# A change to a kernel

A Trainium2 kernel in Tile. Each change is traced through the code before it is run; then its result is given, and at the end why.

## The inputs

From the reference program:

~~~python
D_MODEL = 1024
BATCH = 1
SEQ = 512
DEPTH = 2
N_MIXERS = 4
D_FF = 2816
EPS = 1e-6
S5_GROUP = 16
S5_GROUPS = D_MODEL // S5_GROUP
S5_STATE = 64
DT_MIN = 1e-3
DT_MAX = 1e-1
CONV_W = 31
GM_CHUNK = 128
GM_E = 2 * D_MODEL
GM_HEADS = 8
HEAD_DIM = 64
AT_HEADS = D_MODEL // HEAD_DIM
PATTERNS = ((128, 1), (512, 4), (2048, 16))
N_PATTERNS = len(PATTERNS)
BLOCK = 128
NUM_BUCKETS = 32
MAX_DISTANCE = 2048
kernel_name = "hybrid_interleaved_s5_conv_gmlp_dilated_attn"
~~~

The reference program's inputs, by name, type and shape:

~~~text
x: float32 [1, 512, 1024]
norm_pre: float32 [2, 3, 1024]
norm_post: float32 [2, 3, 1024]
ffn_w1: float32 [2, 2, 1024, 2816]
ffn_w3: float32 [2, 2, 1024, 2816]
ffn_w2: float32 [2, 2, 2816, 1024]
rel_bias: float32 [32, 48]
s5_w_in: float32 [1, 1024, 1024]
s5_a_re: float32 [1, 64, 64]
s5_a_im: float32 [1, 64, 64]
s5_log_dt: float32 [1, 64]
s5_b_re: float32 [1, 64, 64, 16]
s5_b_im: float32 [1, 64, 64, 16]
s5_c_re: float32 [1, 64, 16, 64]
s5_c_im: float32 [1, 64, 16, 64]
s5_d: float32 [1, 1024]
s5_w_glu: float32 [1, 1024, 1024]
s5_b_glu: float32 [1, 1024]
s5_w_out: float32 [1, 1024, 1024]
cv_w_in: float32 [1, 1024, 2048]
cv_b_in: float32 [1, 2048]
cv_dw: float32 [1, 31, 1024]
cv_dw_b: float32 [1, 1024]
cv_ln_g: float32 [1, 1024]
cv_ln_b: float32 [1, 1024]
cv_w_out: float32 [1, 1024, 1024]
cv_b_out: float32 [1, 1024]
gm_w_in: float32 [0, 1024, 4096]
gm_b_in: float32 [0, 4096]
gm_ln_g: float32 [0, 2048]
gm_ln_b: float32 [0, 2048]
gm_w_s: float32 [0, 8, 128, 128]
gm_b_s: float32 [0, 8, 128]
gm_w_out: float32 [0, 2048, 1024]
gm_b_out: float32 [0, 1024]
at_w_qkv: float32 [0, 1024, 9216]
at_w_out: float32 [0, 1024, 1024]
~~~

## The kernel

This version passes the check below. Parts that the changes do not touch are left out, as marked.

~~~python
from contextlib import ExitStack
import concourse.bass as bass
import concourse.tile as tile
from concourse import mybir
from concourse._compat import with_exitstack
F32 = mybir.dt.float32
F32R = mybir.dt.float32r
AF = mybir.ActivationFunctionType
ALU = mybir.AluOpType
P = 128
T = 512
NK = 8
NF = 22
EPS_SUM = 1024e-6
V_PRE, V_POST, V_BGLU, V_CBIN, V_DWB, V_LNG, V_LNB, V_CBOUT, V_DW = 0, 48, 96, 104, 120, 128, 136, 144, 152
CONV_W = 31
ND = 9
C_TAPS = (31, 0, 21, None, None, None, 20, 17)
NL = 2
S5_ORDER = "ptskwdcgol"
C_DIAG = (0, 6)
BUD_D = (6, 7, 7, 18, 20, 21)
BUD_G = (6, 7, 7, 12, 13, 13)
FFN_AHEAD = 3
PACE_D = (5,) * 20
PACE_E = (2,) * 20
# ... lines 27 to 29 left out
def trunk(ctx: ExitStack, tc: tile.TileContext, h, plan):
    nc = tc.nc
    PE, ACT, DVE, POOL = nc.tensor, nc.scalar, nc.vector, nc.gpsimd
    ctx.enter_context(tc.manual_schedule())
    cpool = ctx.enter_context(tc.tile_pool(name="cpool", bufs=1))
    pages = ctx.enter_context(tc.tile_pool(name="pages", bufs=39))
    rawp = ctx.enter_context(tc.tile_pool(name="rawp", bufs=3))
    statp = ctx.enter_context(tc.tile_pool(name="statp", bufs=2))
    tmpp = ctx.enter_context(tc.tile_pool(name="tmpp", bufs=5))
    psp = ctx.enter_context(tc.tile_pool(name="psp", bufs=8, space=bass.MemoryType.PSUM))
    count = [0]
    def nm(s):
        count[0] += 1
        return f"{s}{count[0]}"
    def page(dt=F32R):
        return pages.tile([P, 2, T], dt, tag="pg", name=nm("pg"))
    def flat(v):
        return v.rearrange("p a b -> p (a b)")
    def tmp():
        return tmpp.tile([P, T], F32, tag="tmp", name=nm("tmp"))
    def psum():
        return psp.tile([P, T], F32, tag="ps", name=nm("ps"))
    x = cpool.tile([P, NK, T], F32, name="x")
    vec = cpool.tile([P, h["vec"].shape[1]], F32, name="vec")
    gsc = cpool.tile([P, 96], F32, name="gsc")
    ones = cpool.tile([P, P], F32, name="ones")
    eps = cpool.tile([P, 1], F32, name="eps")
    lng = cpool.tile([P, 8], F32, name="lng")
    units = [h[name][i] for name, i in plan["units"]]
    NU = len(units)
# ... lines 60 to 62 left out
    def w_dma(n):
        while ptr["dma"] <= min(n, NU - 1):
            r = rawp.tile([P, 1024], F32, tag="raw", name=nm("raw"))
            nc.sync.dma_start(out=r, in_=units[ptr["dma"]])
            raws[ptr["dma"]] = r
            ptr["dma"] += 1
    def want(n):
        while ptr["split"] <= min(n, NU - 1):
            u = ptr["split"]
            w_dma(u)
            r = raws.pop(u)
            hi, lo = page(), page()
            hv, lv = hi.rearrange("p a b -> p (a b)"), lo.rearrange("p a b -> p (a b)")
            ACT.copy(hv, r)
            lo_engine[0].tensor_tensor(lv, r, hv.bitcast(F32), op=ALU.subtract)
            halves[u] = tuple(v.rearrange("p (k m) -> p k m", m=P) for v in (hv, lv))
            ptr["split"] += 1
            w_dma(u + 3)
    def mm3(out, u, s, xh, xl, start, stop):
        hi, lo = halves[u]
        PE.matmul(out, lhsT=hi[:, s, :], rhs=xh, start=start, stop=False)
        PE.matmul(out, lhsT=hi[:, s, :], rhs=xl, start=False, stop=False)
        PE.matmul(out, lhsT=lo[:, s, :], rhs=xh, start=False, stop=stop)
    def stat(acc):
        ps = psum()
        PE.matmul(ps[:, : acc.shape[1]], lhsT=ones, rhs=acc, start=True, stop=True)
        return ps[:, : acc.shape[1]]
    def rsqrt_steps(ps, y):
        n = y.shape[1]
        y0, u = tmp()[:, :n], tmp()[:, :n]
        ACT.activation(y0, ps, AF.Abs_reciprocal_sqrt, bias=eps)
        return [
            lambda: DVE.scalar_tensor_tensor(u, y0, -0.5, y0, op0=ALU.mult, op1=ALU.mult),
            lambda: DVE.scalar_tensor_tensor(u, ps, EPS_SUM, u, op0=ALU.add, op1=ALU.mult),
            lambda: DVE.scalar_tensor_tensor(y, u, 1.5, y0, op0=ALU.add, op1=ALU.mult),
        ]
    def rsqrt(ps, y):
        for f in rsqrt_steps(ps, y):
            f()
    def stat_tile():
        return statp.tile([P, T], F32, tag="acc", name=nm("acc"))
    def y_tile():
        return statp.tile([P, T], F32, tag="y", name=nm("y"))
    bg = {q: [] for q in "DEKTQP"}
    def pump(q, n=1):
        while n and bg[q]:
            if next(bg[q][0], StopIteration) is StopIteration:
                bg[q].pop(0)
            else:
                n -= 1
    def flush():
        while any(bg.values()):
            for q in "DEQKTP":
                pump(q)
    FULL = slice(0, T)
    HALVES = (slice(0, T // 2), slice(T // 2, T))
    def split_hi(k, cs, xn, pre, acc2):
        ACT.activation(xn[k][:, 0, cs], x[:, k, cs], AF.Copy, scale=gsc[:, pre + k : pre + k + 1])
        if k == 0:
            ACT.activation(acc2[:, cs], x[:, k, cs], AF.Square)
        else:
            sq = tmp()
            ACT.activation(sq[:, cs], x[:, k, cs], AF.Square)
            POOL.tensor_tensor(acc2[:, cs], acc2[:, cs], sq[:, cs], op=ALU.add)
    def split_lo(k, cs, xn, pre):
        g = gsc[:, pre + k : pre + k + 1]
        DVE.scalar_tensor_tensor(
            xn[k][:, 1, cs], x[:, k, cs], g, xn[k][:, 0, cs].bitcast(F32), op0=ALU.mult, op1=ALU.subtract
        )
    def entry_step(k, cs, xn, u0, ps4, outs=range(4)):
        for j in outs:
            mm3(ps4[j][:, cs], u0 + j, k, xn[k][:, 0, cs], xn[k][:, 1, cs], k == 0, k == NK - 1)
    def start(pre):
        xn = [page() for _ in range(NK)]
        acc2 = stat_tile()
        ps4 = [psum() for _ in range(4)]
# ... lines 139 to 149 left out
    def entry_norm(e):
        ps = stat(e["acc2"])
        e["y"] = y_tile()
        rsqrt(ps, e["y"])
    def proj(u0, nk, rhs, post, nl, pre, xn, bias=None, lead=None):
        acc, acc2 = stat_tile(), stat_tile()
        hp = [page(F32) for _ in range(4)]
        hs = [hp[m // 2][:, m % 2, :] for m in range(NK)]
        un = u0 + nk
        def unit(m, k):
            return u0 + (m * nk + k) // 8, (m * nk + k) % 8
        def product(m, k, ps, cs):
            u, s = unit(m, k)
            mm3(ps, u, s, rhs[k][:, 0, cs], rhs[k][:, 1, cs], k == 0, k == nk - 1)
        def evac(m, ps, cs):
            plus(square(m, ps, cs), cs)
        def square(m, ps, cs):
            sq = tmp() if m else acc
            ACT.activation(sq[:, cs], ps, AF.Square, bias=0.0 if bias is None else bias[:, m : m + 1])
            return sq
        def plus(sq, cs):
            if sq is not acc:
                DVE.tensor_tensor(acc[:, cs], acc[:, cs], sq[:, cs], op=ALU.add)
        def copy(m, ps, cs):
            if bias is None:
                DVE.tensor_copy(hs[m][:, cs], ps)
            else:
                DVE.tensor_scalar(hs[m][:, cs], ps, bias[:, m : m + 1], None, op0=ALU.add)
        if lead is not None:
            want(unit(3, nk - 1)[0])
            ps4 = [psum() for _ in range(4)]
            for s in range(2 * nk + 2):
                ck = lead(s)
                if ck:
                    for m in range(4):
                        product(m, ck[1], ps4[m][:, ck[0]], ck[0])
            want(unit(4, nk - 1)[0])
            for m in range(4):
                evac(m, ps4[m], FULL)
                copy(m, ps4[m], FULL)
        pend = None
# ... lines 191 to 209 left out
        last = range(NK - nl, NK)
        A, B = HALVES
# ... lines 212 to 236 left out
        pb = psb[NK - 1]
        todo = [(cs, k) for cs in HALVES for k in range(NK)]
        ps4 = [psum() for _ in range(4)] if pre is not None else None
        ts = {}
        def scaled(cs, k):
            ts[cs.start, k] = t = tmp()
            DVE.tensor_tensor(t[:, cs], hs[k][:, cs], y[:, cs], op=ALU.mult)
        def added(cs, k):
            t = ts.pop((cs.start, k))
            DVE.scalar_tensor_tensor(
                x[:, k, cs], t[:, cs], gsc[:, post + k : post + k + 1], x[:, k, cs], op0=ALU.mult, op1=ALU.add
            )
            if pre is not None:
                split_hi(k, cs, xn, pre, acc2)
            else:
                (nc.sync, nc.scalar)[k % 2].dma_start(out=h["out"][:, k, cs], in_=x[:, k, cs])
        side = []
# ... lines 254 to 276 left out
        return {"xn": xn, "ps": ps4, "acc2": acc2, "u": un} if pre is not None else None
    def ffn(e, post, pre, new_xn=None):
        u0, xn = e["u"], e["xn"]
        g = []
        def evac(m, pa, pb):
            y = e["y"]
            a, b = tmp(), tmp()
            DVE.tensor_tensor(a, pa, y, op=ALU.mult)
            ACT.activation(a, a, AF.Silu)
            DVE.tensor_tensor(b, pb, y, op=ALU.mult)
            DVE.tensor_tensor(a, a, b, op=ALU.mult)
            t = page()
            ACT.copy(t[:, 0, :], a)
            DVE.tensor_tensor(t[:, 1, :], a, t[:, 0, :].bitcast(F32), op=ALU.subtract)
            g.append(t)
        pend = None
# ... lines 293 to 321 left out
    if any(k == "s5" for k, _ in plan["subs"]):
        drp = ctx.enter_context(tc.tile_pool(name="drp", bufs=1, space=bass.MemoryType.DRAM))
        tab_d = drp.tile([8, P, 3584], F32, name="tab_d")
        f_d = drp.tile([256, P], F32, name="f_d")
        u_d = drp.tile([8, P, T], F32, name="u_d")
        y_d = drp.tile([8, P, T], F32, name="y_d")
        m4 = cpool.tile([P, 32], F32, name="m4")
    def s5_params(tb, F):
# ... lines 330 to 336 left out
        def new():
            return free.pop()
        def tt(a, b, op, o=None):
            o = new() if o is None else o
            DVE.tensor_tensor(o, a, b, op=op)
            return o
        def ts(a, c, op, c2=None, op2=None, o=None):
            o = new() if o is None else o
            if op2 is None:
                DVE.tensor_scalar(o, a, c, None, op0=op)
            else:
                DVE.tensor_scalar(o, a, c, c2, op0=op, op1=op2)
            return o
        def stt(a, c, b, op, op2, o=None):
            o = new() if o is None else o
            DVE.scalar_tensor_tensor(o, a, c, b, op0=op, op1=op2)
            return o
        M, A, S = ALU.mult, ALU.add, ALU.subtract
        MAGIC = 12582912.0
        def rnd(v):
            ts(v, MAGIC, A, o=v)
            return ts(v, MAGIC, S, o=v)
        def give(*vs):
            free.extend(vs)
# ... lines 361 to 413 left out
        def cmul(a, b, o):
            t1, t2 = tt(a[0], b[0], M), tt(a[1], b[1], M)
            t3, t4 = tt(a[0], b[1], M), tt(a[1], b[0], M)
            tt(t1, t2, S, o=o[0])
            tt(t3, t4, A, o=o[1])
            give(t1, t2, t3, t4)
            return o
# ... lines 421 to 424 left out
        tt(dt, ai, M, o=v)
        cs, sn = new(), new()
# ... lines 427 to 442 left out
        tt(mag, cs, M, o=a1[0])
        tt(mag, sn, M, o=a1[1])
# ... lines 445 to 449 left out
        tt(mag, mag, M, o=mag)
        tt(mag, mag, M, o=m4)
# ... lines 452 to 454 left out
        tt(den, t2, A, o=den)
        DVE.reciprocal(den, den)
        f = (new(), new())
        tt(nr, ar, M, o=f[0])
# ... lines 459 to 461 left out
        tt(nr, ai, M, o=t2)
# ... lines 463 to 474 left out
        def turned():
            pst = [psum() for _ in range(2)]
            for a in range(2):
                PE.transpose(pst[a][:, :P], F[:, a * P : a * P + P], ident)
            bg["T"].append(store(pst))
            yield
        def store(pst):
            ft = tmp()[:, :256].rearrange("p (a c) -> p a c", a=2)
            for a in range(2):
                DVE.tensor_copy(ft[:, a, :], pst[a][:, :P])
            nc.sync.dma_start(out=f_d.rearrange("(a r) c -> r a c", a=2), in_=ft)
            yield
        bg["K"].append(turned())
    def s5_turn(tb):
        H = page(F32).rearrange("p r (q c) -> p r q c", c=16)
# ... lines 490 to 501 left out
        for i in range(8):
            E = page(F32).rearrange("p r (q c) -> p r q c", q=4)
# ... lines 504 to 516 left out
    def s5_in():
        M, A, S = ALU.mult, ALU.add, ALU.subtract
        def load(i):
            bt, fb = page(F32), page(F32)
            nc.sync.dma_start(out=flat(bt), in_=h["s5b"][i, :, :1024])
            for t in range(4):
                src = f_d[t * 64 + i * 8 : t * 64 + i * 8 + 8, :].rearrange("r c -> (r c)")
                nc.sync.dma_start(out=flat(fb)[32 * t : 32 * t + 32, :], in_=src.partition_broadcast(32))
            return bt, fb
# ... lines 526 to 538 left out
    def s5_ops(tb, F):
        M, A, S = ALU.mult, ALU.add, ALU.subtract
        Fv = F.rearrange("p (t i r q) -> p t i r q", t=4, i=8, r=2)
        quads = lambda z: z.rearrange("p (q k g) -> p q k g", q=4, k=4)
        def load(i):
            cb = page(F32)
            nc.sync.dma_start(out=flat(cb)[:, :640], in_=h["s5b"][i, :, 1024:])
            return flat(cb)[:, :640].rearrange("p (n q g) -> p n q g", n=5, q=4)
# ... lines 547 to 558 left out
        def toeplitz(i, v, bx, ps):
            mm = bx[:, 0, :]
            DVE.memset(mm, 0.0)
            mv, pv = quads(mm), quads(ps)
            for t in range(4):
                s = slice(32 * t, 32 * t + 32)
                DVE.tensor_copy(mv[s, :, t:4, :], pv[s, :, 0 : 4 - t, :])
                DVE.tensor_tensor(mv[s, :, t, :], mv[s, :, t, :], v[s, 4], op=A)
            nc.sync.dma_start(out=tab_d[i, :, 3072:3584], in_=mm)
            yield
# ... lines 569 to 608 left out
        def params():
            p0, p1 = (flat(page(F32)) for _ in range(2))
            F, tb = p0[:, 640:896], {}
            for j, n in enumerate(("ar", "ai", "nar", "nai")):
                tb[n] = p0[:, 160 * j : 160 * j + 160].rearrange("p (q k) -> p q k", k=5)
            for j, n in enumerate(("er", "ei")):
                tb[n] = p1[:, 224 * j : 224 * j + 224].rearrange("p (j q) -> p j q", j=7)
            tb["turn"] = lambda: bg["E"].append(s5_turn(tb))
            yield from s5_params(tb, F)
            bg["Q"].append(s5_ops(tb, F))
            bg["P"].append(s5_in())
        bg["D"].append(params())
    def s5(e, post, pre):
        u0, xn = e["u"], e["xn"]
        M, A, D = ALU.mult, ALU.add, ALU.subtract
# ... lines 624 to 626 left out
        def load(i, parts):
            if not 0 <= i <= 7:
                return
            for a in parts:
                v = page(F32)
                w = 512 if a == 3 else 1024
                nc.sync.dma_start(out=flat(v)[:, :w], in_=tab_d[i, :, 1024 * a : 1024 * a + w])
                tabs.setdefault(i, {})[a] = v.rearrange("p r (q s) -> p r q s", q=4)
        def stacked(d):
            return d.rearrange("(t f) (q c) -> (f q) t c", t=4, q=4)
        def stack(i):
            if i <= 7:
                u = tmp()
                DVE.tensor_tensor(u, banks.pop(i), e["y"], op=M)
                nc.sync.dma_start(out=stacked(u_d[i]), in_=quad(u))
        def unstack(i):
            if i <= 7:
                nc.sync.dma_start(out=tabs[i][3][:, 1].rearrange("p q c -> p (q c)"), in_=u_d[i])
        def inputs(i):
            p, mu = tabs[i][0], tabs[i][3]
            wk[i] = [quad(psum()) for _ in range(2)]
            for r, b in enumerate(wk[i]):
                for j in range(4):
                    PE.matmul(b[:, j, :], lhsT=p[:, r, j, :], rhs=mu[:, 1, j, :], start=True, stop=True)
        def decay(i):
            if i <= 7:
                cf[i] = stat_tile()
                ACT.copy(quad(cf[i])[:, :, 1:], m4[:, 4 * i : 4 * i + 4].unsqueeze(2).to_broadcast([P, 4, n]))
                POOL.memset(quad(cf[i])[:, :, 0:1], 0.0)
        def turn(i):
            b0, b1 = wk[i]
            c, s = tabs[i][2][:, 0], tabs[i][2][:, 1]
            X, Y = (page(F32).rearrange("p r (q c) -> p r q c", q=4) for _ in range(2))
            DVE.tensor_tensor(X[:, 0], b0, c, op=M)
            DVE.tensor_tensor(Y[:, 0], b1, s, op=M)
            POOL.tensor_tensor(X[:, 0], X[:, 0], Y[:, 0], op=A)
            DVE.tensor_tensor(X[:, 1], b1, c, op=M)
            DVE.tensor_tensor(Y[:, 1], b0, s, op=M)
            POOL.tensor_tensor(X[:, 1], X[:, 1], Y[:, 1], op=D)
            wk[i] = X, Y
        def scan(i):
            X, Y = wk[i]
            f = cf.pop(i)
            for r in range(2):
                DVE.tensor_tensor_scan(
                    Y[:, r].rearrange("p q c -> p (q c)"), f, X[:, r].rearrange("p q c -> p (q c)"), 0.0, op0=M, op1=A
                )
        def back(i):
            X, Y = wk[i]
            c, s = (tabs[i][2][:, r, :, :n] for r in range(2))
            S = st[i] = page(F32).rearrange("p r (q c) -> p r q c", q=4)
            POOL.memset(S[:, :, :, 0:1], 0.0)
            DVE.tensor_tensor(S[:, 1, :, 1:], Y[:, 0, :, :n], s, op=M)
            POOL.tensor_tensor(X[:, 1, :, :n], Y[:, 1, :, :n], s, op=M)
            POOL.tensor_tensor(Y[:, 1, :, :n], Y[:, 1, :, :n], c, op=M)
            DVE.tensor_tensor(X[:, 0, :, :n], Y[:, 0, :, :n], c, op=M)
            POOL.tensor_tensor(S[:, 1, :, 1:], S[:, 1, :, 1:], Y[:, 1, :, :n], op=A)
        def state(i):
            X, Y = wk.pop(i)
            DVE.tensor_tensor(st[i][:, 0, :, 1:], X[:, 0, :, :n], X[:, 1, :, :n], op=D)
        def outputs(i):
            q, mu = tabs[i][1], tabs[i][3]
            del tabs[i]
            S = st.pop(i)
# ... lines 691 to 697 left out
        def gelu(i, ps):
            ys[i] = tmp()
            ACT.activation(ys[i], ps, AF.Gelu_apprx_tanh)
        def y_out(i):
            if i >= 0:
                nc.sync.dma_start(out=y_d[i], in_=ys.pop(i))
        def y_in(i):
            if i >= 0:
                if i % 2 == 0:
                    yf[i], yf[i + 1] = (lambda v: (v[:, 0, :], v[:, 1, :]))(page(F32))
                nc.sync.dma_start(out=quad(yf[i]), in_=stacked(y_d[i]))
        def parts(i):
            if i >= 0:
                t = yhl[i] = page()
                ACT.copy(t[:, 0, :], yf[i])
                DVE.tensor_tensor(t[:, 1, :], yf[i], t[:, 0, :].bitcast(F32), op=D)
        banks = {j: e["ps"][j] for j in range(4)}
        cf = {}
        def win(j, norm=False):
            want(u0 + j)
            banks[j] = psum()
            for k in range(NK):
                mm3(banks[j], u0 + j, k, xn[k][:, 0, :], xn[k][:, 1, :], k == 0, k == NK - 1)
                if norm and k == 4:
                    entry_norm(e)
        g0 = u0 + 8
        def glu_step(j0, bank, k):
            if k >= 0:
                for j in range(4):
                    mm3(bank[j], g0 + j0 + j, k, yhl[k][:, 0, :], yhl[k][:, 1, :], k == 0, k == NK - 1)
# ... lines 728 to 798 left out
        h4.extend(psum() for _ in range(4))
# ... lines 800 to 813 left out
    if any(k == "conv" for k, _ in plan["subs"]):
        drc = ctx.enter_context(tc.tile_pool(name="drc", bufs=1, space=bass.MemoryType.DRAM))
        z_d = drc.tile([8, P, T], F32, name="z_d")
        c_d = drc.tile([8, P, T], F32, name="c_d")
    def conv(e, post, pre):
        u0, xn = e["u"], e["xn"]
        M, A, S = ALU.mult, ALU.add, ALU.subtract
        nat = lambda v: v.rearrange("p (c t) -> p t c", t=4)
        per = lambda v: v.rearrange("p (t c) -> p t c", t=4)
        quad = lambda v: v.rearrange("p (q c) -> p q c", q=4)
        cp = [page(F32) for _ in range(4)]
        cs = [cp[i // 2][:, i % 2, :] for i in range(NK)]
        nk = stat_tile()
        zs, ops = {}, {}
        queue = {"D": [], "G": []}
        fin = []
        def dw(i, w):
            return vec[:, V_DW + 31 * i + w : V_DW + 31 * i + w + 1]
        def gate(i, pa, pb):
            y = e["y"]
            a, b = tmp(), tmp()
            DVE.tensor_tensor(b, pb, y, op=M)
            ACT.activation(b, b, AF.Sigmoid, bias=vec[:, V_CBIN + 8 + i : V_CBIN + 9 + i])
            DVE.tensor_tensor(a, pa, y, op=M)
            bi = vec[:, V_CBIN + i : V_CBIN + i + 1]
            if C_TAPS[i] is None:
                DVE.scalar_tensor_tensor(a, a, bi, b, op0=A, op1=M)
                nc.sync.dma_start(out=z_d[i], in_=a)
                z = pages.tile([P, 4, P + 8], F32, tag="pg", name=nm("pg"))
                DVE.memset(z[:, :, 0:8], 0.0)
                src = z_d[i].rearrange("(q f) (t c) -> t f q c", q=4, t=4)
                for t in range(4):
                    nc.sync.dma_start(out=z[32 * t : 32 * t + 32, :, 8:], in_=src[t])
                zs[i] = z
                return
            z = flat(page(F32))
            DVE.memset(z[:, 0:32], 0.0)
            DVE.scalar_tensor_tensor(nat(z[:, 32:544]), per(a), bi, per(b), op0=A, op1=M)
            n = C_TAPS[i]
            fp = flat(page(F32)) if n else None
            f = [fp[:, :T], fp[:, T:]] if n else None
            if n:
                queue["D"].append(taps_dve(i, z, n, f))
            m = C_DIAG[i - 6] if i >= 6 else 0
            if m:
                diags.append((i, z, n, m))
            if n < CONV_W:
                queue["G"].append(taps_pool(i, z, n, m, f))
        def total(i, a, b, eng):
            eng.tensor_tensor(per(cs[i]), nat(a), nat(b), op=A)
            fin.append(lambda: shifted(i))
        def taps_dve(i, z, n, acc):
            for w in range(n):
                v = z[:, 2 + w : 2 + w + T]
                a = acc[w % 2]
                if w == 0 and i == NK - 1:
                    DVE.scalar_tensor_tensor(nat(a), nat(v), dw(i, w), per(nk), op0=M, op1=A)
                elif w == 0:
                    DVE.tensor_scalar(a, v, dw(i, w), None, op0=M)
                elif w == 1:
                    DVE.tensor_scalar(a, v, dw(i, w), vec[:, V_DWB + i : V_DWB + i + 1], op0=M, op1=A)
                else:
                    DVE.scalar_tensor_tensor(a, v, dw(i, w), a, op0=M, op1=A)
                yield
            if n < CONV_W:
                DVE.tensor_tensor(acc[0], acc[0], acc[1], op=A)
            else:
                total(i, acc[0], acc[1], DVE)
            yield
        def diagonals():
            for i, z, n, m in diags:
                op = flat(page(F32))
                nc.sync.dma_start(out=op[:, : m * P], in_=h["diag"][i - 6, :, n * P : (n + m) * P])
                ps = psum()
                for j in range(m):
                    w = n + j
                    PE.matmul(
                        ps, lhsT=op[:, j * P : j * P + P], rhs=z[:, 2 + w : 2 + w + T], start=j == 0, stop=j == m - 1
                    )
                more[i] = ps
            diags.clear()
        diags, more = [], {}
        def taps_pool(i, z, n, m, part):
            bufs = [v[:, j, :] for v in [page(F32) for _ in range(3)] for j in range(2)]
            acc, free = bufs[0], bufs[1:]
            for w in range(n + m, CONV_W):
                v = z[:, 2 + w : 2 + w + T]
                if w == n + m:
                    b = vec[:, V_DWB + i : V_DWB + i + 1] if n == 0 else 0.0
                    ACT.activation(acc, v, AF.Identity, scale=dw(i, w), bias=b)
                else:
                    a = free[w % 5]
                    ACT.activation(a, v, AF.Copy, scale=dw(i, w))
                    if w < CONV_W - 1 or n:
                        POOL.tensor_tensor(acc, acc, a, op=A)
                    else:
                        total(i, acc, a, POOL)
                yield
            if n:
                fin.append(lambda: both(i, acc, part[0]))
        def both(i, a, b):
            if i in more:
                DVE.tensor_tensor(b, more[i], b, op=A)
            if i == NK - 1:
                ends.extend((a, b))
            else:
                total(i, a, b, DVE)
        def shifted(i):
            if i == 0:
                ps = psum()
                PE.matmul(ps, lhsT=ones, rhs=cs[0], start=True, stop=True)
                fin.append(lambda: shift(ps))
            fin.append(lambda: sums_of(i))
        def shift(ps):
            ACT.activation(nk, ps, AF.Copy, scale=-1.0 / P)
            have.append(0)
        have = []
        seen = []
        def sums_of(i):
            if not have:
                fin.append(lambda: sums_of(i))
                return
            if C_TAPS[i] is None:
                DVE.scalar_tensor_tensor(cs[i], cs[i], vec[:, V_DWB + i : V_DWB + i + 1], nk, op0=A, op1=A)
            else:
                DVE.tensor_tensor(cs[i], cs[i], nk, op=A)
            sq = tmp()
            ACT.activation(sq, cs[i], AF.Square)
            seen.append((cs[i], sq))
        def add_sums():
            if not ps12:
                ps12.extend(psum()[:, : T // 2] for _ in range(4))
            while seen:
                first = not added
                c, sq = seen.pop(0)
                for n, ps in enumerate(ps12):
                    PE.matmul(ps, lhsT=ones, rhs=(c, sq)[n % 2][:, HALVES[n // 2]], start=first, stop=False)
                added.append(0)
        ps12, added, ends = [], [], []
        def operators(i):
            t = C_TAPS[:i].count(None)
            op = []
            for a in range(5):
                v = flat(page(F32))
                n = min(1024, 4 * ND * P - 1024 * a)
                nc.sync.dma_start(out=v[:, :n], in_=h["toep"][t, :, 1024 * a : 1024 * a + n])
                op += [v[:, P * d : P * d + P] for d in range(n // P)]
            ops[i] = op
        def banded(i):
            z, op = zs.pop(i), ops.pop(i)
            ps = psum()
            for q in range(4):
                for d in range(ND):
                    PE.matmul(
                        ps[:, q * P : q * P + P],
                        lhsT=op[ND * q + d],
                        rhs=z[:, q, 8 - d : 8 - d + P],
                        start=d == 0,
                        stop=d == ND - 1,
                    )
            return i, ps
        def unstack(i, ps):
            c = page(F32)[:, 0, :]
            ACT.copy(c, ps)
            back.append((i, c))
        def fetch():
            while back:
                i, c = back.pop()
                dst = c_d[i].rearrange("(q f) (t c) -> t f q c", q=4, t=4)
                for t in range(4):
                    nc.sync.dma_start(out=dst[t], in_=quad(c[32 * t : 32 * t + 32, :]))
                nc.sync.dma_start(out=cs[i], in_=c_d[i])
                fin.append(lambda: shifted(i))
        def step(kind, n):
            while n and queue[kind]:
                if next(queue[kind][0], StopIteration) is StopIteration:
                    queue[kind].pop(0)
                else:
                    n -= 1
        def finish():
            now, fin[:] = list(fin), []
            for f in now:
                f()
        banks = [i for i in range(NK) if C_TAPS[i] is None]
        back, done = [], None
        pend = None
        want(u0 + 7)
        operators(banks[0])
        for i in range(2, NK):
            want(u0 + 2 * i + 1)
            pa, pb = psum(), psum()
            for j, ps in enumerate((pa, pb)):
                for k in range(NK):
                    mm3(ps, u0 + 2 * i + j, k, xn[k][:, 0, :], xn[k][:, 1, :], k == 0, k == NK - 1)
                    if i == 2 and j == 0 and k == 4:
                        entry_norm(e)
                if j == 0 and i - 2 in banks:
                    done = banded(i - 2)
            want(u0 + 2 * i + 3)
            if i == 2:
                ACT.preload_act_table(AF.Sigmoid)
                for n in range(2):
                    gate(n, e["ps"][2 * n], e["ps"][2 * n + 1])
            else:
                gate(*pend)
                fetch()
            pend = i, pa, pb
            finish()
            step("D", BUD_D[i - 2])
            step("G", BUD_G[i - 2])
            if i in banks and i > banks[0]:
                operators(i)
            if done:
                unstack(*done)
                done = None
        gate(*pend)
        fetch()
        diagonals()
        want(u0 + 16 + 3)
        while queue["D"] or queue["G"]:
            step("D", 2)
            step("G", 1)
            if len(added) < 5:
                finish()
                add_sums()
        while fin:
            finish()
            add_sums()
        ACT.preload_act_table(AF.Abs_reciprocal_sqrt)
        q, v, y0, w = tmp(), tmp(), tmp(), tmp()
        yp = page(F32)
        y, my = yp[:, 0, :], yp[:, 1, :]
        cz = cs[NK - 1]
        for n, c in enumerate(HALVES):
            t = slice(2 * n, 2 * n + 2)
            DVE.tensor_tensor(per(cz)[:, t], nat(ends[0])[:, t], nat(ends[1])[:, t], op=A)
            ACT.activation(w[:, c], cz[:, c], AF.Square)
            PE.matmul(ps12[2 * n], lhsT=ones, rhs=cz[:, c], start=False, stop=True)
            PE.matmul(ps12[2 * n + 1], lhsT=ones, rhs=w[:, c], start=False, stop=True)
        for n, c in enumerate(HALVES):
            ACT.activation(q[:, c], ps12[2 * n], AF.Square, scale=1.0 / 32)
            DVE.tensor_tensor(v[:, c], ps12[2 * n + 1], q[:, c], op=S)
            ACT.activation(y0[:, c], v[:, c], AF.Abs_reciprocal_sqrt, bias=eps)
        ACT.preload_act_table(AF.Silu)
        def newton(n):
            c = HALVES[n]
            return [
                lambda: DVE.scalar_tensor_tensor(w[:, c], y0[:, c], -0.5, y0[:, c], op0=M, op1=M),
                lambda: DVE.scalar_tensor_tensor(w[:, c], v[:, c], EPS_SUM, w[:, c], op0=A, op1=M),
                lambda: DVE.scalar_tensor_tensor(y[:, c], w[:, c], 1.5, y0[:, c], op0=A, op1=M),
                lambda: DVE.scalar_tensor_tensor(my[:, c], ps12[2 * n], 1.0 / 1024, y[:, c], op0=M, op1=M),
            ]
        for f in newton(0):
            f()
        side = newton(1)
        rhs = [page() for _ in range(NK)]
        todo = [(c, k) for c in HALVES for k in range(NK)]
        def lead(s):
            if s < len(todo):
                c, k = todo[s]
                DVE.tensor_tensor(cs[k][:, c], cs[k][:, c], y[:, c], op=M)
                if side:
                    side.pop(0)()
                DVE.tensor_tensor(cs[k][:, c], cs[k][:, c], my[:, c], op=S)
                ACT.activation(
                    cs[k][:, c], cs[k][:, c], AF.Silu, scale=lng[:, k : k + 1], bias=vec[:, V_LNB + k : V_LNB + k + 1]
                )
                ACT.copy(rhs[k][:, 0, c], cs[k][:, c])
            if s >= 2:
                c, k = todo[s - 2]
                DVE.tensor_tensor(rhs[k][:, 1, c], cs[k][:, c], rhs[k][:, 0, c].bitcast(F32), op=S)
                return c, k
        return proj(
            u0 + 16, NK, rhs, post, NL, pre, [page() for _ in range(NK)], bias=vec[:, V_CBOUT : V_CBOUT + 8], lead=lead
        )
    nc.scalar.dma_start(out=vec, in_=h["vec"])
    for k in range(NK):
        nc.sync.dma_start(out=x[:, k, :], in_=h["x"][:, k, :])
# ... lines 1092 to 1110 left out
        pre = subs[i + 1][1] * 8 if i + 1 < len(subs) else None
        post = 48 + idx * 8
# ... lines 1113 to 1122 left out
    def cols(v):
        return v.reshape(-1, P).T
    def square(w):
        return np.ascontiguousarray(w.reshape(-1, P, w.shape[1] // P, P).transpose(2, 1, 0, 3)).reshape(-1, P, 1024)
# ... lines 1127 to 1195 left out
SUBS = [("ffn", 0), ("s5", 1), ("ffn", 2), ("ffn", 3), ("conv", 4), ("ffn", 5)]
def kernel(**inputs):
# ... lines 1198 to 1202 left out
    h = {n: nc.dram_tensor(n, v.shape, mybir.dt.from_np(v.dtype), kind="ExternalInput").ap() for n, v in arrays.items()}
    h["out"] = nc.dram_tensor("out", (P, NK, T), F32, kind="ExternalOutput").ap()
# ... lines 1205 to 1210 left out
~~~

## The check

Each version is built for the chip and then run in the instruction-level simulator with its race detector on. The run must end, and the outputs must be finite and agree with the reference within bounds. A version can fail by a data race, a semaphore race, a deadlock, NaN or inf, wrong values, a read of memory that it has not written, or a refusal by the build. The simulator fills memory that was never written with NaN and refuses most reads of bytes that still belong to an earlier tile. Tile gives a tile its slot at its first write; tiles of one tag take their slots in the order in which the code first writes them, while other ready work may be reordered; a deadlock over slots is found when the kernel is built.

## Change 1, to the kernel above

~~~diff
--- before.py
+++ after.py
@@ -15,12 +15,13 @@
 V_PRE, V_POST, V_BGLU, V_CBIN, V_DWB, V_LNG, V_LNB, V_CBOUT, V_DW = 0, 48, 96, 104, 120, 128, 136, 144, 152
 CONV_W = 31
 ND = 9
-C_TAPS = (31, 0, 21, None, None, None, 20, 17)
+C_TAPS = (31, 0, 21, None, None, None, 0, 0)
 NL = 2
 S5_ORDER = "ptskwdcgol"
-C_DIAG = (0, 6)
-BUD_D = (6, 7, 7, 18, 20, 21)
-BUD_G = (6, 7, 7, 12, 13, 13)
+C_LAST = ((16, 3), (16, 3), (16, 3), (16, 3))
+BUD_D = (6, 7, 7, 18, 12, 12, 12, 12)
+BUD_G = (6, 7, 7, 12, 7, 7, 7, 7)
+BUD_T = (4, 3)
 FFN_AHEAD = 3
 PACE_D = (5,) * 20
 PACE_E = (2,) * 20
@@ -151,16 +152,16 @@
         ps = stat(e["acc2"])
         e["y"] = y_tile()
         rsqrt(ps, e["y"])
-    def proj(u0, nk, rhs, post, nl, pre, xn, bias=None, lead=None):
+    def proj(u0, nk, rhs, post, nl, pre, xn, bias=None, lead=None, part=None):
         acc, acc2 = stat_tile(), stat_tile()
         hp = [page(F32) for _ in range(4)]
         hs = [hp[m // 2][:, m % 2, :] for m in range(NK)]
         un = u0 + nk
         def unit(m, k):
             return u0 + (m * nk + k) // 8, (m * nk + k) % 8
-        def product(m, k, ps, cs):
+        def product(m, k, ps, cs, part=lambda v, cs: v[:, cs]):
             u, s = unit(m, k)
-            mm3(ps, u, s, rhs[k][:, 0, cs], rhs[k][:, 1, cs], k == 0, k == nk - 1)
+            mm3(ps, u, s, part(rhs[k][:, 0, :], cs), part(rhs[k][:, 1, :], cs), k == 0, k == nk - 1)
         def evac(m, ps, cs):
             plus(square(m, ps, cs), cs)
         def square(m, ps, cs):
@@ -182,7 +183,8 @@
                 ck = lead(s)
                 if ck:
                     for m in range(4):
-                        product(m, ck[1], ps4[m][:, ck[0]], ck[0])
+                        cut = part or (lambda v, cs: v[:, cs])
+                        product(m, ck[1], cut(ps4[m], ck[0]), ck[0], cut)
             want(unit(4, nk - 1)[0])
             for m in range(4):
                 evac(m, ps4[m], FULL)
@@ -818,25 +820,31 @@
     def conv(e, post, pre):
         u0, xn = e["u"], e["xn"]
         M, A, S = ALU.mult, ALU.add, ALU.subtract
+        ALL, EARLY, LATE = (0, T), (0, T // 2), (T // 2, T)
         nat = lambda v: v.rearrange("p (c t) -> p t c", t=4)
-        per = lambda v: v.rearrange("p (t c) -> p t c", t=4)
         quad = lambda v: v.rearrange("p (q c) -> p q c", q=4)
         cp = [page(F32) for _ in range(4)]
         cs = [cp[i // 2][:, i % 2, :] for i in range(NK)]
         nk = stat_tile()
-        zs, ops = {}, {}
+        zs, ops, fs, gs = {}, {}, {}, {}
         queue = {"D": [], "G": []}
-        fin = []
+        fin, have, seen, with_shift = [], [], [], set()
+        def per(v, seg):
+            return v.rearrange("p (t c) -> p t c", t=4)[:, :, seg[0] // 4 : seg[1] // 4]
         def dw(i, w):
             return vec[:, V_DW + 31 * i + w : V_DW + 31 * i + w + 1]
-        def gate(i, pa, pb):
+        def taps(i, seg):
+            return C_LAST[2 * (seg is LATE) + i - 6] if i >= 6 else (C_TAPS[i], 0)
+        def gate(i, pa, pb, seg):
             y = e["y"]
             a, b = tmp(), tmp()
-            DVE.tensor_tensor(b, pb, y, op=M)
-            ACT.activation(b, b, AF.Sigmoid, bias=vec[:, V_CBIN + 8 + i : V_CBIN + 9 + i])
-            DVE.tensor_tensor(a, pa, y, op=M)
+            pv = lambda v: per(v, seg)
+            DVE.tensor_tensor(pv(b), pv(pb), pv(y), op=M)
+            ACT.activation(pv(b), pv(b), AF.Sigmoid, bias=vec[:, V_CBIN + 8 + i : V_CBIN + 9 + i])
+            DVE.tensor_tensor(pv(a), pv(pa), pv(y), op=M)
             bi = vec[:, V_CBIN + i : V_CBIN + i + 1]
-            if C_TAPS[i] is None:
+            n, m = taps(i, seg)
+            if n is None:
                 DVE.scalar_tensor_tensor(a, a, bi, b, op0=A, op1=M)
                 nc.sync.dma_start(out=z_d[i], in_=a)
                 z = pages.tile([P, 4, P + 8], F32, tag="pg", name=nm("pg"))
@@ -846,28 +854,31 @@
                     nc.sync.dma_start(out=z[32 * t : 32 * t + 32, :, 8:], in_=src[t])
                 zs[i] = z
                 return
-            z = flat(page(F32))
-            DVE.memset(z[:, 0:32], 0.0)
-            DVE.scalar_tensor_tensor(nat(z[:, 32:544]), per(a), bi, per(b), op0=A, op1=M)
-            n = C_TAPS[i]
-            fp = flat(page(F32)) if n else None
-            f = [fp[:, :T], fp[:, T:]] if n else None
+            if i not in zs:
+                zs[i] = flat(page(F32))
+                DVE.memset(zs[i][:, 0:32], 0.0)
+            z = zs[i]
+            DVE.scalar_tensor_tensor(nat(z[:, 32 + seg[0] : 32 + seg[1]]), pv(a), bi, pv(b), op0=A, op1=M)
+            if n and i not in fs:
+                fp = flat(page(F32))
+                fs[i] = [fp[:, :T], fp[:, T:]]
             if n:
-                queue["D"].append(taps_dve(i, z, n, f))
-            m = C_DIAG[i - 6] if i >= 6 else 0
+                queue["D"].append(taps_dve(i, z, seg, n, n + m == CONV_W))
             if m:
-                diags.append((i, z, n, m))
-            if n < CONV_W:
-                queue["G"].append(taps_pool(i, z, n, m, f))
-        def total(i, a, b, eng):
-            eng.tensor_tensor(per(cs[i]), nat(a), nat(b), op=A)
-            fin.append(lambda: shifted(i))
-        def taps_dve(i, z, n, acc):
+                diags.append((i, z, seg, n, m))
+            if n + m < CONV_W:
+                queue["G"].append(taps_pool(i, z, seg, n, m))
+        def shifts(i, seg, w):
+            return w == 0 and have and i >= 6
+        def taps_dve(i, z, seg, n, alone):
+            lo, hi = seg
+            acc = [v[:, lo:hi] for v in fs[i]]
             for w in range(n):
-                v = z[:, 2 + w : 2 + w + T]
+                v = z[:, 2 + w + lo : 2 + w + hi]
                 a = acc[w % 2]
-                if w == 0 and i == NK - 1:
-                    DVE.scalar_tensor_tensor(nat(a), nat(v), dw(i, w), per(nk), op0=M, op1=A)
+                if w == 0 and have:
+                    DVE.scalar_tensor_tensor(nat(a), nat(v), dw(i, w), per(nk, seg), op0=M, op1=A)
+                    with_shift.add((i, seg))
                 elif w == 0:
                     DVE.tensor_scalar(a, v, dw(i, w), None, op0=M)
                 elif w == 1:
@@ -875,81 +886,92 @@
                 else:
                     DVE.scalar_tensor_tensor(a, v, dw(i, w), a, op0=M, op1=A)
                 yield
-            if n < CONV_W:
+            if not alone:
                 DVE.tensor_tensor(acc[0], acc[0], acc[1], op=A)
             else:
-                total(i, acc[0], acc[1], DVE)
+                both(i, seg, acc[0], acc[1])
             yield
         def diagonals():
-            for i, z, n, m in diags:
+            for i, z, seg, n, m in diags:
                 op = flat(page(F32))
                 nc.sync.dma_start(out=op[:, : m * P], in_=h["diag"][i - 6, :, n * P : (n + m) * P])
-                ps = psum()
+                lo, hi = seg
+                ps = psum()[:, : hi - lo]
                 for j in range(m):
-                    w = n + j
-                    PE.matmul(
-                        ps, lhsT=op[:, j * P : j * P + P], rhs=z[:, 2 + w : 2 + w + T], start=j == 0, stop=j == m - 1
-                    )
-                more[i] = ps
+                    v = z[:, 2 + n + j + lo : 2 + n + j + hi]
+                    PE.matmul(ps, lhsT=op[:, j * P : j * P + P], rhs=v, start=j == 0, stop=j == m - 1)
+                more[i, seg] = ps
             diags.clear()
         diags, more = [], {}
-        def taps_pool(i, z, n, m, part):
-            bufs = [v[:, j, :] for v in [page(F32) for _ in range(3)] for j in range(2)]
+        def taps_pool(i, z, seg, n, m):
+            lo, hi = seg
+            if i not in gs:
+                gs[i] = [v[:, j, :] for v in [page(F32) for _ in range(3)] for j in range(2)]
+            bufs = [v[:, lo:hi] for v in gs[i]]
             acc, free = bufs[0], bufs[1:]
             for w in range(n + m, CONV_W):
-                v = z[:, 2 + w : 2 + w + T]
+                v = z[:, 2 + w + lo : 2 + w + hi]
                 if w == n + m:
                     b = vec[:, V_DWB + i : V_DWB + i + 1] if n == 0 else 0.0
                     ACT.activation(acc, v, AF.Identity, scale=dw(i, w), bias=b)
                 else:
                     a = free[w % 5]
                     ACT.activation(a, v, AF.Copy, scale=dw(i, w))
-                    if w < CONV_W - 1 or n:
+                    if w < CONV_W - 1 or n or m:
                         POOL.tensor_tensor(acc, acc, a, op=A)
                     else:
-                        total(i, acc, a, POOL)
+                        total(i, seg, acc, a, POOL)
                 yield
             if n:
-                fin.append(lambda: both(i, acc, part[0]))
-        def both(i, a, b):
-            if i in more:
-                DVE.tensor_tensor(b, more[i], b, op=A)
-            if i == NK - 1:
-                ends.extend((a, b))
-            else:
-                total(i, a, b, DVE)
-        def shifted(i):
+                fin.append(lambda: both(i, seg, acc, fs[i][0][:, lo:hi]))
+            elif m:
+                fin.append(lambda: total(i, seg, more[i, seg], acc, DVE))
+        def both(i, seg, a, b):
+            if (i, seg) in more:
+                DVE.tensor_tensor(b, more[i, seg], b, op=A)
+            total(i, seg, a, b, DVE)
+        def total(i, seg, a, b, eng):
+            eng.tensor_tensor(per(cs[i], seg), nat(a), nat(b), op=A)
+            fin.append(lambda: shifted(i, seg))
+        def shifted(i, seg):
             if i == 0:
                 ps = psum()
                 PE.matmul(ps, lhsT=ones, rhs=cs[0], start=True, stop=True)
                 fin.append(lambda: shift(ps))
-            fin.append(lambda: sums_of(i))
+            fin.append(lambda: sums_of(i, seg))
         def shift(ps):
             ACT.activation(nk, ps, AF.Copy, scale=-1.0 / P)
             have.append(0)
-        have = []
-        seen = []
-        def sums_of(i):
+        def sums_of(i, seg):
             if not have:
-                fin.append(lambda: sums_of(i))
+                fin.append(lambda: sums_of(i, seg))
                 return
-            if C_TAPS[i] is None:
+            c = per(cs[i], seg)
+            if taps(i, seg)[0] is None:
                 DVE.scalar_tensor_tensor(cs[i], cs[i], vec[:, V_DWB + i : V_DWB + i + 1], nk, op0=A, op1=A)
-            else:
-                DVE.tensor_tensor(cs[i], cs[i], nk, op=A)
+            elif (i, seg) not in with_shift:
+                DVE.tensor_tensor(c, c, per(nk, seg), op=A)
             sq = tmp()
-            ACT.activation(sq, cs[i], AF.Square)
-            seen.append((cs[i], sq))
+            ACT.activation(per(sq, seg), c, AF.Square)
+            seen.append((seg, cs[i], sq))
         def add_sums():
-            if not ps12:
-                ps12.extend(psum()[:, : T // 2] for _ in range(4))
             while seen:
-                first = not added
-                c, sq = seen.pop(0)
-                for n, ps in enumerate(ps12):
-                    PE.matmul(ps, lhsT=ones, rhs=(c, sq)[n % 2][:, HALVES[n // 2]], start=first, stop=False)
-                added.append(0)
-        ps12, added, ends = [], [], []
+                seg, c, sq = seen.pop(0)
+                for n, half in enumerate((EARLY, LATE)):
+                    if seg is ALL or seg is half:
+                        if half not in sums:
+                            sums[half] = [psum()[:, : T // 2] for _ in range(2)]
+                            added[half] = 0
+                        for ps, v in zip(sums[half], (c, sq)):
+                            PE.matmul(
+                                ps.rearrange("p (t c) -> p t c", t=4),
+                                lhsT=ones,
+                                rhs=per(v, half),
+                                start=added[half] == 0,
+                                stop=added[half] == NK - 1,
+                            )
+                        added[half] += 1
+        sums, added = {}, {}
         def operators(i):
             t = C_TAPS[:i].count(None)
             op = []
@@ -983,7 +1005,7 @@
                 for t in range(4):
                     nc.sync.dma_start(out=dst[t], in_=quad(c[32 * t : 32 * t + 32, :]))
                 nc.sync.dma_start(out=cs[i], in_=c_d[i])
-                fin.append(lambda: shifted(i))
+                fin.append(lambda: shifted(i, ALL))
         def step(kind, n):
             while n and queue[kind]:
                 if next(queue[kind][0], StopIteration) is StopIteration:
@@ -994,97 +1016,105 @@
             now, fin[:] = list(fin), []
             for f in now:
                 f()
+        def drain(half, d=2, g=1):
+            while queue["D"] or queue["G"]:
+                step("D", d)
+                step("G", g)
+            while fin:
+                finish()
+                if fin:
+                    add_sums()
         banks = [i for i in range(NK) if C_TAPS[i] is None]
         back, done = [], None
+        wins = [(i, ALL) for i in range(2, 6)] + [(i, half) for half in (EARLY, LATE) for i in (6, 7)]
         pend = None
         want(u0 + 7)
         operators(banks[0])
-        for i in range(2, NK):
-            want(u0 + 2 * i + 1)
+        for s, (i, seg) in enumerate(wins):
+            want(u0 + min(2 * i + 1, 15))
             pa, pb = psum(), psum()
             for j, ps in enumerate((pa, pb)):
                 for k in range(NK):
-                    mm3(ps, u0 + 2 * i + j, k, xn[k][:, 0, :], xn[k][:, 1, :], k == 0, k == NK - 1)
+                    o, xh, xl = ps, xn[k][:, 0, :], xn[k][:, 1, :]
+                    if seg is not ALL:
+                        o, xh, xl = (per(v, seg) for v in (o, xh, xl))
+                    mm3(o, u0 + 2 * i + j, k, xh, xl, k == 0, k == NK - 1)
                     if i == 2 and j == 0 and k == 4:
                         entry_norm(e)
-                if j == 0 and i - 2 in banks:
-                    done = banded(i - 2)
-            want(u0 + 2 * i + 3)
-            if i == 2:
+                if j == 0 and s in banks:
+                    done = banded(s)
+            want(u0 + min(2 * i + 3, 15))
+            if s == 0:
                 ACT.preload_act_table(AF.Sigmoid)
                 for n in range(2):
-                    gate(n, e["ps"][2 * n], e["ps"][2 * n + 1])
+                    gate(n, e["ps"][2 * n], e["ps"][2 * n + 1], ALL)
             else:
                 gate(*pend)
                 fetch()
-            pend = i, pa, pb
+            pend = i, pa, pb, seg
             finish()
-            step("D", BUD_D[i - 2])
-            step("G", BUD_G[i - 2])
+            step("D", BUD_D[s])
+            step("G", BUD_G[s])
             if i in banks and i > banks[0]:
                 operators(i)
             if done:
                 unstack(*done)
                 done = None
+            if s == 6:
+                diagonals()
+        early = [v for v in queue["D"] + queue["G"]]
+        diagonals()
+        add_sums()
+        want(u0 + 16 + 3)
+        lasts = {q: queue[q] for q in "DG"}
+        drain(EARLY)
+        add_sums()
         gate(*pend)
-        fetch()
-        diagonals()
-        want(u0 + 16 + 3)
-        while queue["D"] or queue["G"]:
-            step("D", 2)
-            step("G", 1)
-            if len(added) < 5:
-                finish()
+        ln = {}
+        def norm(half):
+            q, v, y0, w = (tmp()[:, : T // 2] for _ in range(4))
+            ps1, ps2 = sums[half]
+            yp = page(F32)
+            y, my = (yp[:, j, : T // 2] for j in range(2))
+            ACT.activation(q, ps1, AF.Square, scale=1.0 / 32)
+            DVE.tensor_tensor(v, ps2, q, op=S)
+            ACT.preload_act_table(AF.Abs_reciprocal_sqrt)
+            ACT.activation(y0, v, AF.Abs_reciprocal_sqrt, bias=eps)
+            ACT.preload_act_table(AF.Silu)
+            DVE.scalar_tensor_tensor(w, y0, -0.5, y0, op0=M, op1=M)
+            DVE.scalar_tensor_tensor(w, v, EPS_SUM, w, op0=A, op1=M)
+            DVE.scalar_tensor_tensor(y, w, 1.5, y0, op0=A, op1=M)
+            DVE.scalar_tensor_tensor(my, ps1, 1.0 / 1024, y, op0=M, op1=M)
+            ln[half] = tuple(v.rearrange("p (t c) -> p t c", t=4) for v in (y, my))
+        rhs = [page() for _ in range(NK)]
+        todo = [(half, k) for half in (EARLY, LATE) for k in range(NK)]
+        def lead(s):
+            if s == 0:
+                norm(EARLY)
+            if s in (1, 2):
+                diagonals()
+            if s < NK:
+                step("D", BUD_T[0])
+                step("G", BUD_T[1])
+            if s == NK:
+                drain(LATE)
                 add_sums()
-        while fin:
-            finish()
-            add_sums()
-        ACT.preload_act_table(AF.Abs_reciprocal_sqrt)
-        q, v, y0, w = tmp(), tmp(), tmp(), tmp()
-        yp = page(F32)
-        y, my = yp[:, 0, :], yp[:, 1, :]
-        cz = cs[NK - 1]
-        for n, c in enumerate(HALVES):
-            t = slice(2 * n, 2 * n + 2)
-            DVE.tensor_tensor(per(cz)[:, t], nat(ends[0])[:, t], nat(ends[1])[:, t], op=A)
-            ACT.activation(w[:, c], cz[:, c], AF.Square)
-            PE.matmul(ps12[2 * n], lhsT=ones, rhs=cz[:, c], start=False, stop=True)
-            PE.matmul(ps12[2 * n + 1], lhsT=ones, rhs=w[:, c], start=False, stop=True)
-        for n, c in enumerate(HALVES):
-            ACT.activation(q[:, c], ps12[2 * n], AF.Square, scale=1.0 / 32)
-            DVE.tensor_tensor(v[:, c], ps12[2 * n + 1], q[:, c], op=S)
-            ACT.activation(y0[:, c], v[:, c], AF.Abs_reciprocal_sqrt, bias=eps)
-        ACT.preload_act_table(AF.Silu)
-        def newton(n):
-            c = HALVES[n]
-            return [
-                lambda: DVE.scalar_tensor_tensor(w[:, c], y0[:, c], -0.5, y0[:, c], op0=M, op1=M),
-                lambda: DVE.scalar_tensor_tensor(w[:, c], v[:, c], EPS_SUM, w[:, c], op0=A, op1=M),
-                lambda: DVE.scalar_tensor_tensor(y[:, c], w[:, c], 1.5, y0[:, c], op0=A, op1=M),
-                lambda: DVE.scalar_tensor_tensor(my[:, c], ps12[2 * n], 1.0 / 1024, y[:, c], op0=M, op1=M),
-            ]
-        for f in newton(0):
-            f()
-        side = newton(1)
-        rhs = [page() for _ in range(NK)]
-        todo = [(c, k) for c in HALVES for k in range(NK)]
-        def lead(s):
+                norm(LATE)
             if s < len(todo):
-                c, k = todo[s]
-                DVE.tensor_tensor(cs[k][:, c], cs[k][:, c], y[:, c], op=M)
-                if side:
-                    side.pop(0)()
-                DVE.tensor_tensor(cs[k][:, c], cs[k][:, c], my[:, c], op=S)
-                ACT.activation(
-                    cs[k][:, c], cs[k][:, c], AF.Silu, scale=lng[:, k : k + 1], bias=vec[:, V_LNB + k : V_LNB + k + 1]
-                )
-                ACT.copy(rhs[k][:, 0, c], cs[k][:, c])
+                half, k = todo[s]
+                y, my = ln[half]
+                c = per(cs[k], half)
+                DVE.tensor_tensor(c, c, y, op=M)
+                DVE.tensor_tensor(c, c, my, op=S)
+                ACT.activation(c, c, AF.Silu, scale=lng[:, k : k + 1], bias=vec[:, V_LNB + k : V_LNB + k + 1])
+                ACT.copy(per(rhs[k][:, 0, :], half), c)
             if s >= 2:
-                c, k = todo[s - 2]
-                DVE.tensor_tensor(rhs[k][:, 1, c], cs[k][:, c], rhs[k][:, 0, c].bitcast(F32), op=S)
-                return c, k
+                half, k = todo[s - 2]
+                hi, lo = (per(rhs[k][:, j, :], half) for j in range(2))
+                DVE.tensor_tensor(lo, per(cs[k], half), hi.bitcast(F32), op=S)
+                return half, k
         return proj(
-            u0 + 16, NK, rhs, post, NL, pre, [page() for _ in range(NK)], bias=vec[:, V_CBOUT : V_CBOUT + 8], lead=lead
+            u0 + 16, NK, rhs, post, NL, pre, [page() for _ in range(NK)], bias=vec[:, V_CBOUT : V_CBOUT + 8], lead=lead, part=per
         )
     nc.scalar.dma_start(out=vec, in_=h["vec"])
     for k in range(NK):
~~~

### Trace

1. The diff, hunk by hunk.
 - Constants: `C_TAPS[6]`, `C_TAPS[7]` become 0; `C_LAST` gives (16, 3) to channels 6 and 7 in both halves; `BUD_D` and `BUD_G` grow to eight entries; `BUD_T` is new.
 - `proj`: `part`/`cut` select columns for PSUM and `rhs` in the lead loop.
 - `conv` helpers: `per(v, seg)`, `taps`, per-segment `gate`, dicts `zs`, `fs`, `gs` (tag `pg`).
 - `taps_dve`, `diagonals`, `taps_pool`, `both`, `total`, `shifted`, `sums_of` take a segment. `sq` stays in tag `tmp`.
 - `add_sums`: two PSUM tiles per half, made on demand.
 - Window loop: eight windows instead of six, `diagonals()` at `s == 6`, then `diagonals()`, `add_sums()`, `drain(EARLY)` and the last `gate`.
 - Tail: `norm(half)` and a new `lead`.

2. Shapes of the segment views. `per(v, EARLY)` is [P, 4, 64] with c from 0 to 63, and `LATE` has c from 64 to 127. The matmul's output and moving operand are both [P, 4, 64], 256 columns inside one 2 KiB bank. `nat(z[:, 32:288])` is [P, 4, 64] too. The half window leaves the other columns of `pa` unwritten, and `gate` reads only `pv(pa)`. This closes.

3. First reads of new names. `taps(6, EARLY)` indexes `C_LAST[0]` and `taps(7, LATE)` indexes `C_LAST[3]`. For `LATE`, `zs[6]` already exists and holds the early columns, which the late taps read backwards by up to 30 positions. `nk` is read by the first tap only `if have`, after `shift` wrote it. `more[i, seg]` is set in `diagonals`, at `s == 6` for 6E and 7E, before `both` runs for them. Whether `h["diag"]` covers taps 16 to 18 of channel 6 is set in left-out code; nothing is guessed.

4. Window schedule by hand. Windows: s=0..3 are i=2..5 whole; s=4 is 6E, s=5 is 7E, s=6 is 6L, s=7 is 7L. Gates lag by one: s=0 gates 0 and 1, s=1 gate 2, s=2 gate 3, s=3 gate 4, s=4 gate 5, s=5 gate 6E, s=6 gate 7E, s=7 gate 6L, after the loop 7L. `banded(3..5)` falls at s=3..5, `unstack` at the end of those, `fetch` at s=4..6.

5. When does `have` become true? `taps_dve(0)` has 32 yields. `BUD_D` sums are 6, 13, 20, 38, so it ends at s=3 and appends `shifted(0)`. `taps_pool(1)` has 31 yields; `BUD_G` sums are 6, 13, 20, 32, so `shifted(1)` follows, also at s=3. At s=4 `fetch` adds `shifted(3)`, and `finish` turns the list into shift, sums_of 0, 1, 3. At s=5 `finish` runs `shift`, then three `sums_of`.

6. Does `tmp`, with `bufs=5`, hold the `sq` tiles? Each `sums_of` does `sq = tmp()`, and its only consumer is the PE matmul in `add_sums`. That function is not called inside the window loop.
 - s=5: `sq` for 0, 1, 3 live, three slots.
 - s=6: `gate` 7E takes b and a, so five slots; both free after the write into `z`. `finish` then runs `sums_of(4)`: four `sq` tiles live. Channel 2's `both` also runs here, and `shifted(5)` queues `sums_of(5)`.
 - s=7: `gate` 6L writes `b` (`DVE.tensor_tensor(pv(b), ...)`), the fifth slot. Then `DVE.tensor_tensor(pv(a), pv(pa), pv(y), op=M)` is the first write of `a`, and `b` is still needed by the closing `scalar_tensor_tensor`. Six live tiles against five slots.
 The old loop ended after s=5: three `sq` plus the last gate's two made exactly five, and `add_sums` came soon after. The count agrees with the constant 5.

7. Can `a` get a slot by letting PE run ahead? The release of `sq` for channel 0 needs the matmuls of the first `add_sums`, after the loop. What stands between on PE? After the loop comes `diagonals()` first, and `diags` then holds (6, z, LATE, 16, 3), appended by gate 6L. Its matmuls read `z[:, 2 + n + j + lo : 2 + n + j + hi]`, with lo=256, n=16, hi=512: columns 274 to 529 for j=0. Gate 6L writes columns 288 to 543 through the `scalar_tensor_tensor` that reads `a` itself. So the diagonal matmul waits for gate 6L, which waits for a `tmp` slot, which waits for `add_sums`.

8. Could `add_sums` overtake the diagonal? The PSUM page of the Trainium skill says matmuls start and complete in program order. Even if the scheduler moved ready work, the `sums[half]` tiles and the diagonal's `ps` share tag `ps`. Tiles of one tag are first written in code order, so the sums' banks come after the diagonal's bank, whose first write is the blocked matmul. The cycle stays closed under either reading.

9. Could another `tmp` free up? Tiles of `entry_norm` and of gates 0 to 5 have had all their readers issued earlier. The four `sq` tiles are each kept by `seen`, and every entry is read by matmuls for both halves because `seg is ALL`. No reader of them occurs before the blocked matmul.

10. Remaining places. `drain(EARLY)` runs `finish` and calls `add_sums` only `if fin`, with another `add_sums()` after it. `norm` takes four `tmp` tiles, and `lead` calls it before its own work; it lies past the cycle. Page pressure from unit pages 12 to 15 being reread in the late windows cannot be totalled with lines left out. In `add_sums`, `start` and `stop` count eight channels per half; channels 0 to 5 count for both, so the counts agree.

11. Weighing. The segment arithmetic appears sound and no unordered access was found. The `tmp` cycle is met at gate 6L on every schedule: four held `sq` tiles plus `a` and `b` exceed five slots, and the only release sits behind a matmul that needs that gate. The forecast is a slot deadlock, expected to be found when the kernel is built.

Verdict before the run: it deadlocks (chance of passing: 5 in 100).

### Result

The version deadlocked.

~~~text
DeadlockException: Deadlock detected!
Tile tmp1673_11562 (needed by I-11566, InstTensorTensor from kernel.py::844) is waiting for a slot of tag 'tmp' of pool 'tmpp' (bufs=5); all of that tag's slots are held by tmp1653_11368, tmp1654_11371, tmp1655_11374, tmp1666_11471, tmp1674_11563.
If the tiles on a line above must be live at the same time, raise bufs= for their tag or give some of them another tag.
  line 1235, in kernel: with tile.TileContext(nc) as tc:
~~~

## Trying a fix

Step 6 found this fault. `tmp1673` is the `a` of `gate` for 6 LATE, and `tmp1674` is its `b`. `tmp1653`, `tmp1654`, `tmp1655` and `tmp1666` are the `sq` tiles of channels 0, 1, 3 and 4. A repair must issue their matmuls before window 7 LATE.

~~~diff
--- before.py
+++ after.py
@@ -1062,4 +1062,5 @@
                 done = None
             if s == 6:
+                add_sums()
                 diagonals()
         early = [v for v in queue["D"] + queue["G"]]
~~~

At s=6 `add_sums` consumes the four `sq` tiles, so gate 6 LATE finds slots. The new risk is PSUM: window 6, four sums and two diagonals fill eight banks. Window 7 then waits for gate 6 LATE, and the 6 LATE diagonal waits for `both` of 6 EARLY; neither of these depends on the blocked matmul. Each half still counts eight channels. A later hidden fault, or wrong values in the new tail, remains possible. Chance of passing: 73 in 100.

The patched version passed the check.

The run confirms that reading the four `sq` tiles at s=6 removes the build's deadlock and that the outputs then agree; the patched version was not run on a chip. The patch cures the fault. The four sums now take their PSUM banks at s=6, so window 7 waits for gate 6 `LATE` to free two. The try's "must issue their matmuls before window 7 LATE" is too strong, since holding gate 6 `LATE` back until after `add_sums` and the drain would also break the cycle.

## Why change 1 failed

The deciding rule is that a tile needs a free slot of its tag at its first write. It is stated with the check, and the message shows it.

Before the change, three `sq` tiles plus the last gate's two filled exactly the five slots of `tmp`. The gate needed no release from `add_sums` to finish.

On a chip. The build stops while the instructions are being ordered, so no program exists and nothing reaches a chip.

The trace in hindsight. Steps 6 and 7 decided it. Recounted: running budget sums of 6, 13, 20, 38 (Vector) and 6, 13, 20, 32 (Pool) finish channels 0 and 1 at s=3, which places the `sq` tiles as step 6 does. The diagonal's columns 274 to 529 and the gate's 288 to 543 also recount.

Step 3 left the extent of `h["diag"]` open and step 10 the total of pages; both rest on left-out lines. The patched version keeps those slices and pages and passed, so neither fails the check.

To carry over. When a change puts more work between the first write of a pooled tile and its last use, count the tiles held at each added step plus those the step itself needs against `bufs`, and check whether work ahead of the releasing instruction needs the blocked one.
